# A change to a kernel

A Trainium2 kernel in Tile. Each change is traced through the code before it is run; then its result is given, and at the end why.

## The inputs

From the reference program:

~~~python
D_MODEL = 1024
BATCH = 1
SEQ = 512
DEPTH = 2
HEAD_DIM = 64
N_HEADS = D_MODEL // HEAD_DIM
MIX_WIDTH = N_HEADS * HEAD_DIM
NSA_HEADS = N_HEADS // 2
NSA_KV = 2
NSA_GROUP = NSA_HEADS // NSA_KV
FOX_HEADS = N_HEADS // 4
SB_HEADS = N_HEADS - NSA_HEADS - FOX_HEADS
ROPE_DIM = HEAD_DIM // 4
ROPE_THETA = 500000.0
CMP_LEN = 32
CMP_STRIDE = 16
CMP_HIDDEN = 2 * HEAD_DIM
SEL_LEN = 64
SEL_TOPN = 16
WINDOW = 512
FORCE_SCORE = 1.0e4
Q_BLOCK = 128
SEL_Q_BLOCK = 64
N_GROUPS = 4
EXPERTS_PER_GROUP = 8
N_EXPERTS = N_GROUPS * EXPERTS_PER_GROUP
EXPERT_TOPK = 2
D_EXPERT = D_MODEL // 2
MOE_CHUNK = 256
EPS = 1e-6
NEG = -1e30
KV_W = NSA_KV * HEAD_DIM
IN_SIZES = (NSA_HEADS * HEAD_DIM, KV_W, KV_W, KV_W, KV_W, KV_W, KV_W, NSA_HEADS * 3,
            FOX_HEADS * HEAD_DIM, FOX_HEADS * HEAD_DIM, FOX_HEADS * HEAD_DIM, FOX_HEADS,
            SB_HEADS * HEAD_DIM, SB_HEADS * HEAD_DIM, SB_HEADS * HEAD_DIM)
D_IN = sum(IN_SIZES)
_drawn_inputs = setup_inputs
def setup_inputs(seed: int = 0) -> dict:
    key = jax.random.key(seed)
    ks = jax.random.split(key, 24)
    L, D = DEPTH, D_MODEL
    def nrm(k, shape, s):
        return s * jax.random.normal(k, shape, jnp.float32)
    return {
        'x': nrm(ks[0], (BATCH, SEQ, D), 1.0),
        'c': nrm(ks[1], (BATCH, D), 1.0),
        'norm1_g': 1.0 + nrm(ks[2], (L, D), 0.02),
        'norm2_g': 1.0 + nrm(ks[3], (L, D), 0.02),
        'ada_w': nrm(ks[4], (L, D, 6 * D), 0.5 * D ** -0.5),
        'ada_b': nrm(ks[5], (L, 6 * D), 0.02),
        'w_in': nrm(ks[6], (L, D, D_IN), D ** -0.5),
        'b_forget': 2.0 + nrm(ks[7], (L, FOX_HEADS), 0.1),
        'cmp_pos_k': nrm(ks[8], (L, CMP_LEN, HEAD_DIM), 0.1),
        'cmp_w1_k': nrm(ks[9], (L, CMP_LEN * HEAD_DIM, CMP_HIDDEN), (CMP_LEN * HEAD_DIM) ** -0.5),
        'cmp_w2_k': nrm(ks[10], (L, CMP_HIDDEN, HEAD_DIM), CMP_HIDDEN ** -0.5),
        'cmp_pos_v': nrm(ks[11], (L, CMP_LEN, HEAD_DIM), 0.1),
        'cmp_w1_v': nrm(ks[12], (L, CMP_LEN * HEAD_DIM, CMP_HIDDEN), (CMP_LEN * HEAD_DIM) ** -0.5),
        'cmp_w2_v': nrm(ks[13], (L, CMP_HIDDEN, HEAD_DIM), CMP_HIDDEN ** -0.5),
        'out_norm_g': 1.0 + nrm(ks[14], (L, MIX_WIDTH), 0.02),
        'w_out': nrm(ks[15], (L, MIX_WIDTH, D), MIX_WIDTH ** -0.5),
        'router_group_w': nrm(ks[16], (L, D, N_GROUPS), D ** -0.5),
        'router_group_b': nrm(ks[17], (L, N_GROUPS), 0.01),
        'router_expert_w': nrm(ks[18], (L, D, N_EXPERTS), D ** -0.5),
        'router_expert_b': nrm(ks[19], (L, N_EXPERTS), 0.01),
        'expert_w1': nrm(ks[20], (L, N_EXPERTS, D, D_EXPERT), D ** -0.5),
        'expert_w3': nrm(ks[21], (L, N_EXPERTS, D, D_EXPERT), D ** -0.5),
        'expert_w2': nrm(ks[22], (L, N_EXPERTS, D_EXPERT, D), D_EXPERT ** -0.5),
        'final_g': 1.0 + nrm(ks[23], (D,), 0.02),
    }
def setup_inputs(seed=0):
    import zlib
    import numpy as np
    out = dict(_drawn_inputs(seed))
    spreads = {}
    factors = {'norm1_g': 4.274,
     'norm2_g': 3.572,
     'b_forget': 5.503,
     'cmp_pos_k': 8.0,
     'out_norm_g': 4.489,
     'router_group_b': 8.0,
     'router_expert_b': 7.085,
     'final_g': 2.903}
    for name, (base, spread) in spreads.items():
        noise = np.random.default_rng([zlib.crc32(name.encode()), seed]).standard_normal(out[name].shape)
        drawn = base * np.exp(spread * noise) if base else spread * noise
        out[name] = __import__('jax').numpy.asarray(drawn.astype(out[name].dtype))
    for name, factor in factors.items():
        out[name] = (out[name] * factor).astype(out[name].dtype)
    return out
~~~

## The kernel

This version passes the check below. Parts that the changes do not touch are left out, as marked.

~~~python
import math
from contextlib import ExitStack
import numpy as np
import concourse.bass as bass
import concourse.tile as tile
from concourse import mybir
from concourse.bass import ds
F32 = mybir.dt.float32
F32R = mybir.dt.float32r
BF = mybir.dt.bfloat16
I32 = mybir.dt.int32
AF = mybir.ActivationFunctionType
OP = mybir.AluOpType
AX = mybir.AxisListType.X
PSUM = bass.MemoryType.PSUM
D, S, L = 1024, 512, 2
NE, DE = 32, 512
EPS = 1e-6
NEG = -1e30
NK = D // 128
NT = S // 128
THETA = 500000.0
LOG_EXP = "natural_log_exp_and_others"
C_ID, C_SEL, C_PM, C_VALID, C_ONE, C_IOTA, C_I16, C_TOK, C_PART, CF_W = 0, 128, 129, 130, 131, 132, 197, 213, 217, 218
NOWHERE = 4096.0
R_COS, R_SIN, R_CCOS, R_CSIN, R_W = 0, 512, 1024, 1088, 1152
# ... lines 27 to 29 left out
MOD = {"sh1": 0, "sc1": 1, "g1": 2, "sh2": 3, "sc2": 4, "g2": 5}
def constants():
# ... lines 32 to 36 left out
    def tables(pos):
        ang = pos.astype(np.float32)[None, :] * inv[d % 8].astype(np.float32)[:, None]
        c, s = np.cos(ang), np.sin(ang)
        c[d >= 16] = 1.0
        s[d < 8] *= -1
        s[d >= 16] = 0.0
        return c, s
    tab = np.zeros((128, R_W), np.float32)
    tab[:, R_COS:R_COS + 512], tab[:, R_SIN:R_SIN + 512] = tables(np.arange(512))
    end = np.tile(np.arange(32) * 16 + 31, 2)
# ... lines 47 to 74 left out
HELD = 2
FREED = "r0 r2 r1 r5 t0 t1 r4 r3"
PT_K = 0, 1024, 1792, 2304
PT_W = 2560
BUFS = {"L": 10, "B": 4, "v": 1, "W": 8, "P": 4, "o": 6, "us": 4}
ROT = [i ^ 8 if i < 16 else i for i in range(32)]
ORDER = (
# ... lines 82 to 84 left out
UNITS = ("sb", "nsa", "fox")
LAST = (3, 2, 1, 0)
XTP = "pj"
MIX = "tab W o P us sm ss v cp cpt ada_s PT PTs"
class K:
    def __init__(self, ctx, tc, a, taps=None, layers=(0, 1), moe=True):
# ... lines 91 to 93 left out
        self.P = ctx.enter_context(tc.tile_pool(name="persist", bufs=1))
        self.R = ctx.enter_context(tc.tile_pool(name="rows", bufs=1, space=bass.MemoryType.DRAM))
        self.free = ["ring"] * RING
        self.ring = ctx.enter_context(tc.tile_pool(name="ring", bufs=RING))
        self.tiles, self.todo = {}, []
# ... lines 99 to 120 left out
    def loads(self, l):
        st = [s for s in self.steps(l) if s != ("lead", 1)]
        if ("lead", 0) in st:
            st.remove(("lead", 0))
            st.insert(4, ("v", 2))
        return st
# ... lines 127 to 170 left out
    def pump(self):
        wait = False
        for x in list(self.todo):
            key, src, shape = x
# ... lines 175 to 178 left out
            if slot is None:
                if own:
                    return
                wait = True
            elif own or not wait:
                self.todo.remove(x)
                self.free.remove(slot)
                self.load(slot, key, src, shape)
    def load(self, slot, key, src, shape):
        x = self.slot(slot, shape, "ring_" + "_".join(map(str, key)))
        load = self.nc.sync.dma_start(out=x, in_=src)
        if self.stay:
            self.tc.keep_in_program_order(load)
        self.tiles[key] = x, slot
        return load
    def early(self, behind=None):
        slots = FREED.split()
# ... lines 196 to 203 left out
        for s in slots:
            i = next(i for i, x in enumerate(self.todo) if (x[0] == once[s] if s in once else x[0] not in once.values()))
            load = self.load(s, *self.todo.pop(i))
            if behind is not None:
                self.tc.add_manual_dep(load.ins, behind.ins.name, mybir.DependencyInfo(
                    mybir.DependencyClass.Sync, mybir.DependencyReason.DATA), reason="behind the first tokens")
        self.stay = False
    def slot(self, slot, shape, name):
        pool, n = {"ring": (self.ring, RING), "B": (self.P, BUFS["B"])}.get(slot) or ((self.T if slot[0] == "t" else self.M), 1)
        return pool.tile(shape, F32, name=name, tag=slot, bufs=n)
    def get(self, *key):
        if key not in self.tiles:
            self.pump()
        return self.tiles[key][0]
    def done(self, *key):
        slot = self.tiles.pop(key)[1]
        if slot[0] != "t":
            self.free.append(slot)
        self.pump()
    def tap(self, name, ap):
        if name in self.taps:
            self.nc.sync.dma_start(out=self.taps[name], in_=ap)
    def ev(self, out, in_):
        self.flip ^= 1
        if self.flip:
            self.nc.scalar.copy(out, in_)
        else:
            self.nc.vector.tensor_copy(out, in_)
    def split(self, hi, lo, x, he=None, le=None):
        (he or self.nc.scalar.copy)(hi, x)
        (le or self.nc.vector).tensor_sub(lo, x, hi)
    def t4(self, tag, shape, dt, name):
        return (self.P if tag == "L" else self.M).tile(shape, dt, name=name, tag=tag, bufs=BUFS[tag])
    def bank(self, name="bank"):
        if self.nb == 8:
            tag = "up" if name == "up" else "b"
        else:
            tag = "T" if name in ("T", "Sc", "hn", "lg", "cmp_p", "cmp_q", "cmp_r") else "pj"
        return self.ps.tile([128, 512], F32, name=name, tag=tag, bufs={"b": 6, "up": 2, "T": 2, "pj": 2}[tag])
    def banks2(self, name):
        return self.ps.tile([128, 2, 512], F32, name=name, tag="S", bufs=2)
    def run(self):
# ... lines 246 to 248 left out
        self.cT = P.tile([128, NK], F32, name="cT")
        nc.gpsimd.dma_start(out=self.cT, in_=a["c"])
        self.x = P.tile([128, NT, D], F32, name="x")
        self.cf = P.tile([128, CF_W], F32, name="cf")
# ... lines 253 to 256 left out
        self.sa = P.tile([128, L, A_W], F32, name="sa")
        nc.gpsimd.dma_start(out=self.sa, in_=a["sa"])
        self.consts()
        self.mods = {l: P.tile([128, 32], F32, name=f"mods{l}") for l in self.layers}
        for l in self.layers:
            self.layer = l
            with ExitStack() as c:
                self.M = c.enter_context(self.tc.tile_pool(name=f"mix{l}", bufs=1, reuse_waits="tile"))
                self.ps = c.enter_context(self.tc.tile_pool(name=f"mps{l}", bufs=1, space=PSUM, reuse_waits="tile"))
                self.nb = 4
                self.mixer()
            if self.moe_on:
                with ExitStack() as c:
                    self.M = c.enter_context(self.tc.tile_pool(name=f"moe{l}", bufs=1, reuse_waits="tile"))
                    self.ps = c.enter_context(self.tc.tile_pool(name=f"eps{l}", bufs=1, space=PSUM, reuse_waits="tile"))
# ... lines 272 to 275 left out
    def consts(self):
        nc, P, a = self.nc, self.P, self.a
        self.ones_bf = P.tile([128, 128], BF, name="ones_bf")
        nc.vector.memset(self.ones_bf, 1.0)
        self.ident = self.cf[:, C_ID:C_ID + 128]
        self.eps = P.tile([128, 1], F32, name="eps")
        nc.vector.memset(self.eps, EPS)
        e = P.tile([128, NK], F32, name="silu_e")
        nc.scalar.activation(e, self.cT, AF.Exp, scale=-1.0)
        nc.vector.tensor_scalar_add(e, e, 1.0)
        nc.vector.reciprocal(e, e)
        nc.vector.tensor_mul(self.cT, self.cT, e)
    def late(self):
        nc, P, a = self.nc, self.P, self.a
        load = lambda out, in_: self.tc.keep_in_program_order(nc.sync.dma_start(out=out, in_=in_))
        self.cbf = P.tile([128, B_BLK], BF, name="cbf")
        self.cr = P.tile([128, CB_W - B_BLK], F32R, name="cr")
        for o, out in ((0, self.cbf), (B_BLK, self.cr)):
            w = out.shape[1]
            cb = self.t4("L", [128, w], F32, "cb")
            load(cb, a["cb"][:, o:o + w])
            nc.vector.tensor_copy(out, cb)
        self.smalls(self.layer, load)
        self.rows(self.layer, load)
    def rows(self, l, load=None):
        self.gr = self.P.tile([128, 512], F32, name="gr", tag="gr", bufs=1)
        for i in range(4):
            (load or self.nc.gpsimd.dma_start)(out=self.gr[32 * i:32 * i + 1, :], in_=self.a["adag"][l, i:i + 1, :])
    def smalls(self, l, load=None):
        load = load or self.nc.gpsimd.dma_start
        load(out=self.tab, in_=self.a["tab"])
        load(out=self.sm, in_=self.a["sm"][l])
    def ada(self, l, nm, c, how):
        nc = self.nc
        self.ada_flush()
        s = self.M.tile([128, 512], F32, name="ada_s", tag="ada_s", bufs=1)
# ... lines 312 to 342 left out
    def ada_flush(self):
        if self.pend:
            for f in self.bits:
                f()
            self.bits = []
            self.ada_sum(*self.pend)
            self.pend = None
# ... lines 350 to 370 left out
    def gate_rows(self, l, g, out):
        for c in range(2):
            i = 32 * ({"g1": 0, "g2": 2}[g] + c)
            p = self.bank("gb_p")
            self.nc.tensor.matmul(p, self.cf[i:i + 1, C_SEL:C_SEL + 1].to_broadcast([1, 128]), self.gr[i:i + 1, :], start=True, stop=True,
                                  tile_position=(i, 0))
            if g == "g1":
                self.ev(out[:, 512 * c:512 * c + 512], p)
            else:
                for b in range(2):
                    self.nc.scalar.copy(out[64 * b:64 * b + 64, b ^ c, :], p[64 * b:64 * b + 64, :])
    def rstd(self, t, junk, table=False):
        nc = self.nc
        ss = self.M.tile([128, 2], F32, name="ss", bufs=4)
        nc.scalar.activation(junk, self.x[:, t, :], AF.Square, accum_out=ss[:, 0:1])
        if table:
            self.tc.keep_in_program_order(nc.scalar.preload_act_table_set(LOG_EXP))
        nc.scalar.activation(ss[:, 1:2], ss[:, 0:1], AF.Ln, scale=1.0 / D, bias=self.eps)
        nc.scalar.activation(ss[:, 1:2], ss[:, 1:2], AF.Exp, scale=-0.5)
        return ss[:, 1:2]
    def add_to_x(self, p, t, c):
        x = self.x[:, t, 512 * c:512 * c + 512]
        self.nc.vector.tensor_add(x, x, p)
    def mixer(self):
# ... lines 395 to 399 left out
        for tag in MIX.split():
            if tag == "tab":
                self.tab = self.M.tile([128, R_W], F32, name="tab")
            elif tag == "sm":
                self.sm = self.M.tile([128, SM_W], F32, name="sm")
            else:
                n, b = {"cp": (128, 2), "cpt": (512, 1), "PTs": (PT_W, 1), "W": (512, BUFS["W"]), "P": (D, BUFS["P"]),
                        "v": (D, 1), "o": (512, BUFS["o"]), "us": (512, BUFS["us"]), "ss": (2, 4), "PT": (512, 2), "ada_s": (512, 1)}[tag]
                self.M.tile([128, n], F32, name="place", tag=tag, bufs=b)
# ... lines 409 to 435 left out
    def half(self, f):
        def go(*a):
            k = f.__name__, a
            if k not in self.halves:
                self.halves[k] = f(*a)
            next(self.halves[k], None)
        return go
    def go_on(self):
        todo, self.later = self.later, []
        for f in todo:
            f()
    def ln1(self, l):
# ... lines 448 to 451 left out
        hs = [self.P.tile([128, 2, 2, 512], F32R, name=f"h{k}", tag="B", bufs=BUFS["B"]) for k in range(NK // 2)]
# ... lines 453 to 458 left out
        def norm(pr):
            for t in (2 * pr, 2 * pr + 1):
                n1[t] = self.t4("P", [128, D], F32, "nrm")
                r = self.rstd(t, n1[t], first and t == 0)
                nc.vector.tensor_scalar_mul(n1[t], self.x[:, t, :], r)
        def turn(pr, kh):
            r = slice(256 * pr, 256 * pr + 256)
            for c in range(2):
# ... lines 467 to 472 left out
                for j, k in enumerate(ks):
                    A, B = mods[:, 8 + k:9 + k], mods[:, k:k + 1]
# ... lines 475 to 490 left out
    def us(self, shape=(128, 512), dt=F32):
        return self.M.tile(list(shape), dt, name="us", bufs=BUFS["us"])
    def split_qk(self, l, c, s, he=None, le=None):
        w = self.get("wqk", l, c)[:, s]
        parts = []
        for h in range(2):
            wh = self.t4("W", [128, 4, 128], F32R, "wh")
            wl = self.t4("W", [128, 4, 128], F32R, "wl")
            self.split(wh, wl, w[:, 4 * h:4 * h + 4, :], he=he, le=le or (self.nc.vector if l == self.layers[0] and c > 5 else self.nc.gpsimd))
            parts.append((wh, wl))
        if s:
            self.done("wqk", l, c)
        return parts
# ... lines 504 to 593 left out
    def gates(self, l):
# ... lines 595 to 603 left out
        g = M.tile([n, 512], F32, name="gT", tag="PT", bufs=2)
        nc.scalar.copy(g, p[:n, :])
        self.later.append(lambda: self.gates_end(g, n))
    def gates_end(self, g, n):
# ... lines 608 to 611 left out
        self.gp1 = M.tile([128, NT, 24], F32, name="gp1")
# ... lines 613 to 615 left out
        f, e = M.tile([4, 512], F32, name="fx", tag="PT", bufs=2), self.us((4, 512))
# ... lines 617 to 623 left out
        self.fr = self.P.tile([128, 512], F32R, name="fr", bufs=1)
# ... lines 625 to 628 left out
    def compress(self, l):
        nc, M, sm = self.nc, self.M, self.sm
        X = [self.t4("L", [128, 4, 8, 32], F32, f"X{h}") for h in range(2)]
# ... lines 632 to 648 left out
        e = M.tile([128, 128], F32, name="cmp_e", tag="cp", bufs=2)
# ... lines 650 to 655 left out
        h = M.tile([128, 128], F32, name="cmp_h", tag="cp", bufs=2)
# ... lines 657 to 666 left out
        u = M.tile([128, 64], F32, name="cmp_u")
        nc.scalar.copy(u, r[:, 0:64])
        self.cv = M.tile([128, 2, 64], F32, name="cv")
        nc.vector.tensor_copy(self.cv, r[:, 64:192].rearrange("p (g d) -> p g d", g=2))
        rot = M.tile([128, 64], F32, name="cmp_rot")
# ... lines 672 to 675 left out
        self.ck = M.tile([128, 2, 64], F32R, name="ck")
# ... lines 677 to 697 left out
    def transposed(self, p, i, o):
        pt = self.bank("T")
        n = 128 * (i + 1)
        for kt in range(i + 1):
            self.nc.tensor.transpose(pt[:, 128 * kt:128 * kt + 128], p[:, 128 * kt:128 * kt + 128], self.ident)
        self.ev(o[:, :n], pt[:, :n])
        return o
    def softmax(self, s, i, gate=None):
        nc, M = self.nc, self.M
        n = 128 * (i + 1)
        m = M.tile([128, 4], F32, name="sm_m", bufs=4)
# ... lines 709 to 720 left out
        pend, last = [], None
# ... lines 722 to 741 left out
    def turned(self, p, i, pts):
        for k in range(0, i + 1, 2):
            t = self.bank("T").rearrange("p (k b q) -> p k b q", k=2, b=2)
            ks = range(k, min(k + 2, i + 1))
            for kt in ks:
                for b in range(2):
                    self.nc.tensor.transpose(t[:, kt - k, b], p[:, b, 128 * kt:128 * kt + 128], self.ident)
            for kt in ks:
                n = 128 * (NT - kt)
                o = pts[:, PT_K[kt]:PT_K[kt] + 2 * n].rearrange("p (b q) -> p b q", b=2)
                self.ev(o[:, :, 128 * (i - kt):128 * (i - kt) + 128], t[:, kt - k])
    def summed(self, pts, v, more=None):
        o = self.bank("O")
        for kt in range(NT):
            n = 128 * (NT - kt)
            for b in range(2):
                self.nc.tensor.matmul(o[64 * b:64 * b + 64, 128 * kt:512], v(kt, b), pts[:, PT_K[kt] + n * b:PT_K[kt] + n * b + n],
                                      start=kt == 0, stop=kt == NT - 1 and more is None, skip_group_check=True,
                                      tile_position=(0, 64 * b))
        if more is not None:
            more(o)
        return o
    def stream(self):
        return self.M.tile([128, PT_W], F32, name="PTs", tag="PTs", bufs=1)
    def weighted(self, s, p, i, v, pts):
        pts = [self.transposed(p[:, b, :], i, pts[b]) for b in range(2)]
        for kt in range(i + 1):
            for b in range(2):
                self.nc.tensor.matmul(s[64 * b:64 * b + 64, 0, 0:128], v(kt, b), pts[b][:, 128 * kt:128 * kt + 128],
                                      start=kt == 0, stop=kt == i, skip_group_check=True, tile_position=(0, 64 * b))
        return s[:, 0, 0:128]
    def nsa(self, l):
        nc, M = self.nc, self.M
        cmp, o, pts = {}, {}, {}
        def score(s, pr, i, j):
            if pr % 2 == 0 and j == 0:
                if i == 0:
                    cmp[0] = M.tile([128, 512], F32, name="cpt", tag="cpt", bufs=1)
                self.nsa_cmp(pr, i, cmp[0])
            self.scores(s, i, self.Q[pr // 2, pr % 2], self.Kt[3, j], B_CAU)
            g = 6 * pr + 1 + j
            return self.softmax(s, i, self.gp1[:, i, g:g + 4:3])
        def out(s, p, pr, i, j):
            v = lambda kt, b: self.V[0][:, kt, 128 * j + 64 * b:128 * j + 64 * b + 64]
            cs = cmp[0]
            def compressed(O, r):
                for b in range(2):
                    h = 32 * (2 * (pr % 2) + b)
                    nc.tensor.matmul(O[64 * b:64 * b + 64, :], self.cv[h:h + 32, b, :], cs[h:h + 32, r],
                                     start=False, stop=True, skip_group_check=True, tile_position=(h, 64 * b))
            if pr < 3:
                if i == 0:
# ... lines 794 to 798 left out
                def end():
                    if j == 0:
                        o[0] = self.o32()
                        nc.scalar.copy(o[0], self.summed(pt, v, lambda O: compressed(O, slice(0, 512))))
                    else:
                        nc.vector.tensor_add(o[0], o[0], self.summed(pt, v))
                        self.head_norm(o[0], pr)
                return end
            if i == LAST[0] and j == 0:
                o[0] = self.O[3] = self.o32()
                pts[0] = self.stream().rearrange("p (n q) -> p n q", q=512)
            r = slice(128 * i, 128 * i + 128)
            c = o[0][:, r]
            O = self.weighted(s, p, i, v, [pts[0][:, 2 * j + b] for b in range(2)])
# ... lines 813 to 819 left out
    def nsa_cmp(self, pr, i, out):
        nc, M = self.nc, self.M
        s = self.bank("Sc")
        for b in range(2):
            q = self.Q[pr // 2, b]
            for j, (x, y) in enumerate(((0, 0), (0, 1), (1, 0))):
                nc.tensor.matmul(s[:, 64 * b:64 * b + 64], q[:, x, 128 * i:128 * i + 128], self.ck[:, y, :],
                                 start=b == 0 and j == 0, stop=False, skip_group_check=True)
        nc.tensor.matmul(s[:, :128], self.cbf[:, B_ID:B_ID + 128],
                         self.cbf[:, None, B_CMP + 32 * i:B_CMP + 32 * i + 32].to_broadcast([128, 4, 32]),
                         start=False, stop=True, skip_group_check=True)
        s3 = s[:, :128].rearrange("p (h n) -> p h n", h=4)
        m = M.tile([128, 8], F32, name="cm", bufs=2)
        nc.vector.tensor_reduce(m[:, 0:4], s3, AX, OP.max)
        p = M.tile([128, 4, 32], F32, name="cp", bufs=2)
# ... lines 835 to 842 left out
        def end():
            t = self.bank("T")
            nc.tensor.transpose(t[:, :128], p.rearrange("p h n -> p (h n)"), self.ident)
            nc.vector.tensor_copy(out[:, 128 * i:128 * i + 128], t[:, :128])
# ... lines 847 to 849 left out
        def out(s, p, pr, i):
            if i == 0:
                pts[0] = self.stream()
            self.turned(p, i, pts[0])
            if i < NT - 1:
                return
            pt, v = pts[0], self.V[1 if c == 4 else 2]
            def end():
                o = self.o32()
                self.nc.scalar.copy(o, self.summed(pt, lambda kt, b: v[:, kt, 128 * pr + 64 * b:128 * pr + 64 * b + 64]))
                self.head_norm(o, c + pr)
            return end
        return out
    def fox(self, l):
        def score(s, pr, i):
            self.scores(s, i, self.Q[4, pr], self.Kt[5, pr], B_CAU, fox=2 * pr)
            return self.softmax(s, i)
        return self.units([(pr, i) for pr in range(2) for i in range(NT)], score, self.pair_out(4))
# ... lines 868 to 886 left out
    def o32(self):
        return self.t4("o", [128, 512], F32, "o32")
    def head_norm(self, o, pr):
        nc, M = self.nc, self.M
        sq = M.tile([128, 512], F32, name="sq", tag="PT", bufs=2)
# ... lines 892 to 894 left out
        def end():
            p = self.bank("hn")
            for j in range(2):
                nc.tensor.matmul(p, self.cr[:, 0:128], hl[:, j, :], start=j == 0, stop=j == 1)
            nc.scalar.activation(sq, p, AF.Ln, bias=self.eps)
            nc.scalar.activation(sq, sq, AF.Exp, scale=-0.5)
            g = self.sm[:, S_ON + pr:S_ON + pr + 1]
            nc.vector.scalar_tensor_tensor(o, o, g, sq, op0=OP.mult, op1=OP.mult)
            self.tap(f"o{pr}", o)
            self.O[pr] = o
# ... lines 905 to 924 left out
    def split_o(self, k):
        oh = self.t4("L", [128, 2, 512], F32R, f"oh{k}")
        self.split(oh[:, 0, :], oh[:, 1, :], self.O[k])
        return oh
    def out_proj(self, l, ks):
        oh, parts = self.ready[ks]
        for k in ks:
            if k not in oh:
                oh[k] = self.split_o(k)
        for c in range(2):
            for t in range(NT):
                self.out_tile(t, c, oh, parts)
            yield
    def wo_parts(self, w):
        x = self.t4("W", [128, 512], F32R, "woh"), self.t4("W", [128, 512], F32R, "wol")
        self.split(*x, w, le=self.nc.gpsimd)
        return x
    def tail(self, l, n):
        if n not in self.tails:
            self.tails[n] = self.tail_steps(l, n)
        next(self.tails[n], None)
    def tail_steps(self, l, n):
# ... lines 947 to 966 left out
        for c in range(2):
            p = self.bank("po")
            nc.tensor.matmul(p, o, w[:, 512 * c:512 * c + 512], start=True, stop=True)
            self.add_to_x(p, i, c)
        if self.moe_on:
            yield
# ... lines 973 to 977 left out
    def out_tile(self, t, c, oh, parts):
        nc = self.nc
        p = self.bank("po")
        for n, k in enumerate(oh):
            for i, (x, y) in enumerate(((0, 0), (1, 0), (0, 1))):
                nc.tensor.matmul(p, oh[k][:, x, 128 * t:128 * t + 128], parts[k, c][y], start=n == 0 and i == 0,
                                 stop=n == len(oh) - 1 and i == 2)
        self.add_to_x(p, t, c)
    def router(self, l):
        nc, sm, mods = self.nc, self.sm, self.mods[l]
        self.ada_flush()
        p = self.bank("rb")
        for k in range(NK):
            nc.tensor.matmul(p[:, :36], mods[:, 16 + k:17 + k].to_broadcast([128, 128]),
                             sm[:, S_WR + 36 * k:S_WR + 36 * k + 36], start=k == 0, stop=k == NK - 1)
        b = sm[:, S_RB:S_RB + 36]
        nc.vector.tensor_add(b, b, p[:, :36])
        w = sm[:, S_WR:S_WR + 288].rearrange("p (k c) -> p k c", k=NK)
        nc.vector.tensor_mul(w, w, mods[:, 24:32, None].to_broadcast([128, NK, 36]))
    def moe(self):
# ... lines 998 to 1000 left out
        self.gb = self.M.tile([128, 2, 512], F32, name="gb2")
        for tag, shape in (("F", [128, 512]), ("sil", [128, 4, 64]), ("hT", [128, 4, 64])):
            self.M.tile(shape, F32, name="place", tag=tag, bufs=2)
        with self.tc.tile_pool(name=f"two{l}", bufs=1, reuse_waits="tile") as self.T:
# ... lines 1005 to 1011 left out
        with self.tc.tile_pool(name=f"rest{l}", bufs=1, reuse_waits="tile") as self.N:
# ... lines 1013 to 1031 left out
    def moe_parts(self, l, n):
        t = LAST[n]
        nx = self.nx.pop(t)
        self.nc.scalar.activation(nx, self.x[:, t, :], AF.Copy, scale=self.rs[t])
        self.nc.scalar.dma_start(out=self.rows_n[128 * t:128 * t + 128, :], in_=nx)
    def route_start(self):
        sc = lambda name, *shape: self.P.tile([128] + list(shape), F32, name=name)
        self.nx, self.rs = {}, {}
        self.rows_n = self.R.tile([S, D], F32, name=f"rows{self.layer}")
        self.lo = sc("lo", NT, 36)
        self.desc = sc("desc", 32)
        self.nc.vector.tensor_scalar(self.desc, self.cf[:, C_IOTA:C_IOTA + 32], -1.0, 32.0, op0=OP.mult, op1=OP.add)
        self.rg, self.rv, self.rk = sc("rg", NT), sc("rv", NT, 8), sc("rk", NT, 8)
        r4 = self.P.tile([128, 4, NT, 32], F32, name="r4", tag="fr", bufs=1)
        self.key, self.rank, self.wt, self.roh = r4[:, 0], r4[:, 1], r4[:, 2], r4[:, 3]
        self.sel = self.P.tile([128, NT, 32], BF, name="selb")
        self.cnt = sc("cnt", 32)
    def route_tile(self, t):
        nc = self.nc
# ... lines 1051 to 1065 left out
    def route(self):
        nc, M, sel = self.nc, self.M, self.sel
        sc = lambda name, *shape: M.tile([128] + list(shape), F32, name=name)
        p = self.bank("rank")
        for t in range(NT):
            us = [u for u in LAST if u <= t]
            for u in us:
                lhs = self.cbf[:, B_LT:B_LT + 128] if u == t else self.ones_bf
                nc.tensor.matmul(p[:, 32 * t:32 * t + 32], lhs, sel[:, u, :], start=t == 0, stop=u == us[-1],
                                 skip_group_check=True)
        for u in range(NT):
            nc.tensor.matmul(p[:, 128:160], self.ones_bf, sel[:, u, :], start=False, stop=u == NT - 1,
                             skip_group_check=True)
        nc.vector.scalar_tensor_tensor(self.rank, p[:, :128].rearrange("p (t e) -> p t e", t=NT), 1.0, sel,
                                       op0=OP.add, op1=OP.mult)
        nc.scalar.copy(self.cnt, p[:, 128:160])
        self.tap("rank", self.rank)
    def shares(self):
        nc = self.nc
        sc = lambda name, *shape: self.M.tile([128] + list(shape), F32, name=name)
        dg, d, e = sc("dg", NT, 4), sc("ld4", NT, 32), self.rv[:, :, 1:2]
        sg, r = sc("sg", NT, 1), sc("rr", NT, 1)
        keep = self.tc.keep_in_program_order
        keep(nc.vector.tensor_sub(dg, self.lo[:, :, :4], self.rg[:, :, None].to_broadcast([128, NT, 4])))
        keep(nc.vector.tensor_sub(e, e, self.rv[:, :, 0:1]))
        nc.scalar.activation(dg, dg, AF.Exp)
        nc.scalar.activation(e, e, AF.Exp)
# ... lines 1093 to 1101 left out
    def places(self):
        nc = self.nc
        q = self.bank("rankT")
        for t in range(NT):
            nc.tensor.transpose(q[0:32, 128 * t:128 * t + 128], self.rank[:, t, :], self.ident)
        self.rankT = self.N.tile([32, 512], F32R, name="rankT")
        nc.vector.tensor_copy(self.rankT, q[0:32, :])
    def chunks(self):
        nc, N, cf, cnt = self.nc, self.N, self.cf, self.cnt
        sc = lambda name, *shape: N.tile([128] + list(shape), F32, name=name)
        thr = sc("thr", 7)
        nc.vector.tensor_scalar_mul(thr, cf[:, C_IOTA + 1:C_IOTA + 8], 64.0)
        gt = N.tile([128, 32, 7], F32, name="gt", tag="us", bufs=BUFS["us"])
        nc.vector.tensor_tensor(gt, cnt[:, :, None].to_broadcast([128, 32, 7]), thr[:, None, :].to_broadcast([128, 32, 7]),
                                op=OP.is_gt)
        ex = sc("ex", 32)
        nc.vector.tensor_reduce(ex, gt, AX, OP.add)
        end = sc("end", 32)
        one = sc("one", 32)
        nc.vector.memset(one, 1.0)
        nc.vector.tensor_tensor_scan(end, one, ex, 0.0, OP.mult, OP.add)
        le = N.tile([128, 16, 32], F32, name="le", tag="us", bufs=BUFS["us"])
        i16 = cf[:, C_I16:C_I16 + 16]
        nc.vector.tensor_tensor(le, end[:, None, :].to_broadcast([128, 16, 32]), i16[:, :, None].to_broadcast([128, 16, 32]),
                                op=OP.is_le)
        ce, cs = sc("ce", 16), sc("cs", 16)
        nc.vector.tensor_reduce(ce, le, AX, OP.add)
        nc.vector.tensor_mul(le, le, ex[:, None, :].to_broadcast([128, 16, 32]))
        nc.vector.tensor_reduce(cs, le, AX, OP.add)
        nc.vector.tensor_sub(cs, i16, cs)
        self.cbase = sc("cbase", 16)
        nc.vector.tensor_scalar(self.cbase, cs, 64.0, 65.0, op0=OP.mult, op1=OP.add)
        nc.vector.tensor_scalar_min(ce, ce, 31.0)
        self.ci = N.tile([128, 17], I32, name="ci")
        nc.vector.tensor_copy(self.ci[:, 0:16], ce)
        nc.vector.tensor_copy(self.ci[:, 16:17], end[:, 31:32])
    def experts(self, l):
        nc, M = self.nc, self.M
        mods = self.mods[l][:, 16:32]
        G, XE, U, F, H, Y, ST = {}, {}, {}, {}, {}, {}, {}
        XR = [self.t4("L", [128, D], F32, f"xr{b}") for b in range(2)]
        small = self.t4("L", [128, 256], F32, "small")
        SC = small[:, 0:32]
        pieces = self.t4("L", [128, NT, 16, 8], BF, "pieces")
        index = M.tile([128, 16], I32, name="index")
# ... lines 1147 to 1150 left out
        nc.vector.tensor_copy(pieces[:, :, :, 1:2], self.cf[:, C_PART:C_PART + 1, None, None].to_broadcast([128, NT, 16, 1]))
        pe = self.tc.keep_in_program_order
        def tokens():
            wt = self.wt.rearrange("p t (e c) -> p t e c", c=2)
            rest = small[:, 128:256].rearrange("p (t e c) -> p t e c", t=NT, c=2)
            for i in range(3):
                x = pieces[:, :, :, 2 + 2 * i:4 + 2 * i]
                nc.vector.tensor_copy(x, wt if i == 0 else rest)
                if i < 2:
                    nc.vector.tensor_sub(rest, wt if i == 0 else rest, x)
        def onehot(pr):
            G[pr] = M.tile([128, NT, 2, 64], BF, name="G", tag="G", bufs=3)
            nc.vector.tensor_tensor(G[pr], self.rank[:, :, 2 * pr:2 * pr + 2, None].to_broadcast([128, NT, 2, 64]),
                                    self.cf[:, None, None, C_IOTA + 1:C_IOTA + 65].to_broadcast([128, NT, 2, 64]), op=OP.is_equal)
        def locate(pr, a=0, b=8):
            p = self.bank("wc")
            for t in LAST:
                pe(nc.tensor.matmul(p[:, a:b], G[pr][:, t].rearrange("p e s -> p (e s)"), pieces[:, t, pr, a:b],
                                    start=t == LAST[0], stop=t == LAST[-1]))
            if a == 0:
                nc.vector.tensor_scalar(index[:, pr:pr + 1], p[:, 0:1], p[:, 1:2], NOWHERE, op0=OP.add, op1=OP.add)
            if b == 8:
                for c in range(2):
                    r = slice(64 * c, 64 * c + 64)
                    nc.vector.tensor_reduce(SC[r, 2 * pr + c:2 * pr + c + 1], p[r, 2 + c:8:2], AX, OP.add)
        def gather(pr):
            return nc.gpsimd.indirect_dma_start(out=XR[pr % 2], out_offset=None, in_=self.rows_n[:, :],
                                                in_offset=bass.IndirectOffsetOnAxis(ap=index[:, pr:pr + 1], axis=0),
                                                bounds_check=S - 1, oob_is_err=False)
        def turn(pr, h):
            if h == 0:
                XE[pr] = self.t4("L", [128, NK, 128], F32, "xeT")
            p = self.bank("xg")
            for k in range(4):
                pe(nc.tensor.transpose(p[:, 128 * k:128 * k + 128], XR[pr % 2][:, 512 * h + 128 * k:512 * h + 128 * k + 128],
                                       self.ident))
            for i in range(4):
                k = 4 * h + i
                nc.scalar.activation(XE[pr][:, k, :], p[:, 128 * i:128 * i + 128], AF.Identity,
                                     scale=mods[:, 8 + k:9 + k], bias=mods[:, k:k + 1])
        def up(e):
            pr, o = divmod(e, 2)
            p = U[e] = self.bank("up")
            for h in range(4):
                w = self.get("w13", l, e, h)
                for kk in range(2):
                    k = 2 * h + kk
                    for b in range(2):
                        pe(nc.tensor.matmul(p[64 * b:64 * b + 64, :], XE[pr][:, k, 64 * o:64 * o + 64], w[:, b if o else 1 - b, kk, :],
                                            start=k == 0, stop=k == 7, skip_group_check=True, tile_position=(0, 64 * b)))
                self.done("w13", l, e, h)
            if e == 0:
# ... lines 1203 to 1205 left out
            F[e] = M.tile([128, 512], F32, name="F", tag="F", bufs=2)
            nc.scalar.activation(F[e], p, AF.Copy, scale=SC[:, e:e + 1])
        def act(e):
            p = self.bank("fT")
            for f in range(4):
                pe(nc.tensor.transpose(p[:, 128 * f:128 * f + 128], F[e][:, 128 * f:128 * f + 128], self.ident))
            p3 = p.rearrange("p (f s) -> p f s", f=4)
            s = M.tile([128, 4, 64], F32, name="sil", tag="sil", bufs=2)
            a, b = (0, 64) if e % 2 else (64, 0)
            nc.scalar.activation(s, p3[:, :, a:a + 64], AF.Silu)
            H[e] = M.tile([128, 4, 64], F32, name="hT", tag="hT", bufs=2)
            nc.vector.tensor_mul(H[e], s, p3[:, :, b:b + 64])
        def down(e, then=None):
            p = self.bank("down")
            pr, o = divmod(e, 2)
            if o == 0:
                Y[pr] = [self.t4("L", [128, 2, 512], F32R, nm) for nm in ("Yh", "Yl")]
            for f in range(4):
                w = self.get("w2", l, e, f // 2)
                for b in range(2):
                    c = b ^ o
                    pe(nc.tensor.matmul(p[64 * b:64 * b + 64, :], H[e][:, f, :], w[:, f % 2, 512 * c:512 * c + 512],
                                        start=f == 0, stop=f == 3, skip_group_check=True, tile_position=(0, 64 * b)))
                if f % 2:
                    self.done("w2", l, e, f // 2)
                if f == 0 and then is not None:
                    act(then)
            return p
        def down_out(e, p):
            pr, o = divmod(e, 2)
            y = self.N.tile([128, 512], F32, name="us", bufs=BUFS["us"])
            nc.vector.tensor_mul(y, p, self.gb[:, o, :])
            for b in range(2):
                r, c = slice(64 * b, 64 * b + 64), b ^ o
                self.split(Y[pr][0][r, c, :], Y[pr][1][r, c, :], y[r, :])
        def places(pr, c):
            p = self.bank("sb")
            o = B_E32 - B_BLK + 32 * c + 2 * pr
            w = self.N.tile([32, 2, 64], F32R, name="rsel", bufs=2)
            nc.vector.tensor_copy(w, self.cr[0:32, o:o + 2, None].to_broadcast([32, 2, 64]))
            pe(nc.tensor.matmul(p, w.rearrange("p a b -> p (a b)"), self.rankT, start=True, stop=True))
            s = self.N.tile([128, 512], F32R, name="S", bufs=4)
            nc.vector.tensor_scalar(s, p, self.cf[:, C_PM:C_PM + 1], None, op0=OP.is_equal)
            ST[pr, c] = s
        def scatter(pr, tiles):
            for t in tiles:
                for c in range(2):
                    p = self.bank("sc")
                    for j in range(2):
                        pe(nc.tensor.matmul(p, ST[pr, c][:, 128 * t:128 * t + 128], Y[pr][j][:, c, :], start=j == 0, stop=j == 1))
                    self.add_to_x(p, t, c)
        self.limit = True
        for pr in range(3):
            onehot(pr)
            locate(pr, 0, 2)
            if pr < 2:
                first = gather(pr)
            if pr == 0:
                self.early(first)
        self.shares()
        tokens()
        turn(0, 0)
        turn(0, 1)
        gather(2)
        for e in range(NE):
            pr, o = divmod(e, 2)
            up(e)
            if pr < 15:
                turn(pr + 1, o)
                if o and pr < 13:
                    gather(pr + 3)
            if o == 0 and pr < 13:
                locate(pr + 3)
                if pr < 12:
                    onehot(pr + 4)
            if e > 1:
                places((e - 2) // 2, o)
            if e == 0:
                act(0)
                continue
            p = down(e - 1, e)
            if e == 1:
                yield
                self.places()
            if e == 3:
                self.chunks()
            if e > 2:
                scatter((e - 3) // 2 if o else (e - 4) // 2, (0, 1) if o else (2, 3))
            down_out(e - 1, p)
        p = down(NE - 1)
        scatter(14, (2, 3))
        down_out(NE - 1, p)
        places(15, 0)
        places(15, 1)
        self.overflow(l)
        z = self.N.tile([128, 1], F32, name="z")
        nc.scalar.copy(z, self.x[:, 0, 0:1])
        self.tc.keep_in_program_order(nc.scalar.preload_act_table_set(LOG_EXP))
        scatter(NE // 2 - 1, range(NT))
        self.limit = False
        self.tap("x2", self.x)
    def overflow(self, l):
        nc, M, a = self.nc, self.M, self.a
        mods = self.mods[l][:, 16:32]
        n = nc.values_load(self.ci[0:1, 16:17], min_val=0, max_val=15)
        with self.tc.For_i(0, n, 1) as i:
            e = nc.values_load(self.ci[0:1, ds(i, 1)], engines=[mybir.EngineType.SP, mybir.EngineType.DVE],
                               min_val=0, max_val=31)
            r = M.tile([128, NT, 2], F32, name="ov_r")
            nc.vector.tensor_scalar(r[:, :, 0:1], self.rank[:, :, ds(e, 1)], self.cbase[:, ds(i, 1)], None, op0=OP.subtract)
            nc.vector.tensor_copy(r[:, :, 1:2], self.wt[:, :, ds(e, 1)])
            G = self.t4("L", [128, NT, 2, 64], F32, "ov_G")
            rows = [self.t4("L", [128, D], F32, "ov_n") for _ in range(NT)]
            for t in range(NT):
# ... lines 1320 to 1322 left out
                                        self.cf[:, None, C_IOTA:C_IOTA + 64].to_broadcast([128, 2, 64]), op=OP.is_equal)
            p = self.bank("wc")
            for t in range(NT):
                nc.tensor.matmul(p[64:128, 0:1], G[:, t, 0, :], r[:, t, 1:2], start=t == 0, stop=t == NT - 1,
                                 tile_position=(0, 64))
            sc = M.tile([128, 4], F32, name="wsc", bufs=2)
            nc.vector.memset(sc[0:64, 0:1], 1.0)
            nc.vector.tensor_copy(sc[64:128, 0:1], p[64:128, 0:1])
            xe = M.tile([128, NK, 64], F32, name="ov_x", tag="F", bufs=2)
            for k in range(NK):
                p = self.bank("xg")
                for t in range(NT):
                    nc.tensor.matmul(p[:, 0:64], rows[t][:, 128 * k:128 * k + 128], G[:, t, 0, :],
                                     start=t == 0, stop=t == NT - 1)
                nc.scalar.activation(xe[:, k, :], p[:, 0:64], AF.Identity, scale=mods[:, 8 + k:9 + k], bias=mods[:, k:k + 1])
            p = self.bank("up")
            for h in range(4):
                w = self.slot(f"r{h}", [128, 2, 2, 512], "ov_w")
                nc.sync.dma_start(out=w, in_=a["expert_w13"][l][ds(e, 1), h].rearrange("o p b k n -> p (o b) k n"))
                for b in range(2):
                    for kk in range(2):
                        k = 2 * h + kk
                        nc.tensor.matmul(p[64 * b:64 * b + 64, :], xe[:, k, :], w[:, b, kk, :], start=k == 0, stop=k == 7,
                                         skip_group_check=True, tile_position=(0, 64 * b))
            f = M.tile([128, 512], F32, name="F", bufs=2)
            nc.scalar.activation(f, p, AF.Copy, scale=sc[:, 0:1])
            p = self.bank("fT")
            for k in range(4):
                nc.tensor.transpose(p[:, 128 * k:128 * k + 128], f[:, 128 * k:128 * k + 128], self.ident)
            p3 = p.rearrange("p (f s) -> p f s", f=4)
            s = M.tile([128, 4, 64], F32, name="sil", bufs=2)
            nc.scalar.activation(s, p3[:, :, 0:64], AF.Silu)
            hT = M.tile([128, 4, 64], F32, name="hT", bufs=2)
            nc.vector.tensor_mul(hT, s, p3[:, :, 64:128])
            p = self.bank("down")
            for k in range(4):
                if k % 2 == 0:
                    w = self.slot(f"r{4 + k // 2}", [128, 2, D], "ov_w")
                    nc.sync.dma_start(out=w, in_=a["expert_w2"][l][ds(e, 1), k // 2].rearrange("o p k n -> p (o k) n"))
                for b in range(2):
                    nc.tensor.matmul(p[64 * b:64 * b + 64, :], hT[:, k, :], w[:, k % 2, 512 * b:512 * b + 512],
                                     start=k == 0, stop=k == 3, skip_group_check=True, tile_position=(0, 64 * b))
            y = M.tile([128, 512], F32, name="ov_y", tag="F", bufs=2)
            nc.vector.tensor_mul(y, p, self.gb[:, 0, :])
            p = self.bank("ST")
            for t in range(NT):
                nc.tensor.transpose(p[:, 128 * t:128 * t + 128], G[:, t].rearrange("p a s -> p (a s)"), self.ident)
            st = self.N.tile([128, 512], F32, name="ov_st", tag="us", bufs=BUFS["us"])
            nc.vector.tensor_copy(st, p)
            for t in range(NT):
                for c in range(2):
                    r = slice(64 * c, 64 * c + 64)
                    p = self.bank("sc")
                    nc.tensor.matmul(p, st[r, 128 * t:128 * t + 128], y[r, :], start=True, stop=True, tile_position=(64 * c, 0))
                    self.add_to_x(p, t, c)
    def final(self):
        nc = self.nc
        with self.tc.tile_pool(name="fin", bufs=1, reuse_waits="tile") as self.M:
            fg = self.M.tile([128, D], F32, name="fg")
            nc.gpsimd.dma_start(out=fg, in_=self.a["fg"])
            for t in range(NT):
                o = self.M.tile([128, D], F32, name="fo", bufs=4)
                r = self.rstd(t, o)
                for c in range(2):
                    h = slice(512 * c, 512 * c + 512)
                    nc.vector.scalar_tensor_tensor(o[:, h], self.x[:, t, h], r, fg[:, h], op0=OP.mult, op1=OP.mult)
                    nc.sync.dma_start(out=self.a["out"][128 * t:128 * t + 128, h], in_=o[:, h])
def layout(i):
    g = {k: np.asarray(v) for k, v in i.items()}
    cf, tab, cb = constants()
    r = {"x": g["x"].reshape(S, D), "c": np.ascontiguousarray(g["c"].reshape(NK, 128).T), "cf": cf, "tab": tab, "cb": cb}
    r["expert_w2"] = np.ascontiguousarray(g["expert_w2"].reshape(L, NE, 2, 2, 128, D).transpose(0, 1, 2, 4, 3, 5))
    for n in ("cmp_w1_k", "cmp_w1_v"):
        r[n] = np.ascontiguousarray(g[n].reshape(L, 16, 128, 128).transpose(0, 2, 1, 3))
    r["ada_w"] = np.ascontiguousarray(g["ada_w"].reshape(L, 2, 4, 128, 12, 512).transpose(0, 4, 1, 3, 2, 5))
    w13 = np.stack([g["expert_w1"], g["expert_w3"]], axis=2).reshape(L, NE, 2, 4, 2, 128, DE)
    r["expert_w13"] = np.ascontiguousarray(w13.transpose(0, 1, 3, 5, 2, 4, 6))
    w = g["w_in"].reshape(L, NK, 128, -1)
# ... lines 1401 to 1406 left out
    on = np.concatenate([pairs(g["out_norm_g"][:, :512], 1), g["out_norm_g"][:, 512:]], axis=1)
# ... lines 1408 to 1415 left out
    bf[:, 0:4, 0] = g["b_forget"]
    pe = lambda v: v.reshape(L, 16, 128).transpose(0, 2, 1)
    wr = np.concatenate([g["router_group_w"], g["router_expert_w"]], axis=-1)
    ab = g["ada_b"].reshape(L, 6, 1024)
    r["sm"] = np.ascontiguousarray(np.concatenate([
        col(on),
        rep(g["router_group_b"]), rep(g["router_expert_b"]), bf,
        pe(g["cmp_pos_k"]), pe(g["cmp_pos_v"]),
        wr.reshape(L, 8, 128, 36).transpose(0, 2, 1, 3).reshape(L, 128, 288),
        g["cmp_w2_k"], g["cmp_w2_k"], g["cmp_w2_v"], wx], axis=-1))
# ... lines 1426 to 1429 left out
    r["fg"] = np.ascontiguousarray(np.broadcast_to(g["final_g"][None], (128, D)))
    assert r["sm"].shape[-1] == SM_W and r["sa"].shape[-1] == A_W
    return r
def kernel(**inputs):
    import concourse.bacc as bacc
    from concourse.bass_utils import run_bass_kernel_spmd
    nc = bacc.Bacc("TRN2", target_bir_lowering=False, num_devices=1)
    arrays, args = {}, {}
    for name, v in layout(inputs).items():
        arrays["in_" + name] = v
        args[name] = nc.dram_tensor("in_" + name, v.shape, F32, kind="ExternalInput").ap()
    args["out"] = nc.dram_tensor("out_x", (S, D), F32, kind="ExternalOutput").ap()
# ... lines 1442 to 1446 left out
~~~

## The check

Each version is built for the chip and then run in the instruction-level simulator with its race detector on. The run must end, and the outputs must be finite and agree with the reference within bounds. A version can fail by a data race, a semaphore race, a deadlock, NaN or inf, wrong values, a read of memory that it has not written, or a refusal by the build. The simulator fills memory that was never written with NaN and refuses most reads of bytes that still belong to an earlier tile. Tile gives a tile its slot at its first write; tiles of one tag take their slots in the order in which the code first writes them, while other ready work may be reordered; a deadlock over slots is found when the kernel is built. The race detector takes semaphore waits and drains, with what follows from them, as order. Queue order serves between TensorE's matmuls and transposes, except in the row-tile case below; on another engine it does not order a compute instruction's write after an earlier compute instruction's read, whatever the distance. It also counts as data races, when nothing orders them, two engines on one PSUM bank and 32-partition quadrant, reads included; two matmuls from different row tiles of one tiling mode into one bank and quadrant; and two Pool instructions in which different Q7 cores both read or both write the same 16 partitions, the cores being counted from each operand's start partition. A wait on an engine's compute instruction covers its earlier compute instructions. Most reads of SBUF or PSUM bytes last written under another tensor's name are refused, padding included.

## Change 1, to the kernel above

~~~diff
--- before.py
+++ after.py
@@ -1247,13 +1247,17 @@
             s = self.N.tile([128, 512], F32R, name="S", bufs=4)
             nc.vector.tensor_scalar(s, p, self.cf[:, C_PM:C_PM + 1], None, op0=OP.is_equal)
             ST[pr, c] = s
-        def scatter(pr, tiles):
+        def scatter(pr, tiles, keep=False, into=None):
+            ps = {}
             for t in tiles:
                 for c in range(2):
-                    p = self.bank("sc")
+                    p = ps[t, c] = into[t, c] if into else self.bank("up" if keep else "sc")
                     for j in range(2):
-                        pe(nc.tensor.matmul(p, ST[pr, c][:, 128 * t:128 * t + 128], Y[pr][j][:, c, :], start=j == 0, stop=j == 1))
-                    self.add_to_x(p, t, c)
+                        pe(nc.tensor.matmul(p, ST[pr, c][:, 128 * t:128 * t + 128], Y[pr][j][:, c, :],
+                                            start=j == 0 and not into, stop=j == 1 and not keep, skip_group_check=True))
+                    if not keep:
+                        self.add_to_x(p, t, c)
+            return ps
         self.limit = True
         for pr in range(3):
             onehot(pr)
@@ -1280,6 +1284,9 @@
                     onehot(pr + 4)
             if e > 1:
                 places((e - 2) // 2, o)
+            if e == NE - 1:
+                places(15, 0)
+                places(15, 1)
             if e == 0:
                 act(0)
                 continue
@@ -1289,19 +1296,18 @@
                 self.places()
             if e == 3:
                 self.chunks()
-            if e > 2:
+            if 2 < e < NE - 1:
                 scatter((e - 3) // 2 if o else (e - 4) // 2, (0, 1) if o else (2, 3))
             down_out(e - 1, p)
-        p = down(NE - 1)
-        scatter(14, (2, 3))
-        down_out(NE - 1, p)
-        places(15, 0)
-        places(15, 1)
+        down_out(NE - 1, down(NE - 1))
+        scatter(14, (0, 1, 2))
+        last = scatter(14, (3,), keep=True)
         self.overflow(l)
         z = self.N.tile([128, 1], F32, name="z")
         nc.scalar.copy(z, self.x[:, 0, 0:1])
         self.tc.keep_in_program_order(nc.scalar.preload_act_table_set(LOG_EXP))
-        scatter(NE // 2 - 1, range(NT))
+        scatter(NE // 2 - 1, (0, 1, 2))
+        scatter(NE // 2 - 1, (3,), into=last)
         self.limit = False
         self.tap("x2", self.x)
     def overflow(self, l):
@@ -1335,7 +1341,7 @@
                     nc.tensor.matmul(p[:, 0:64], rows[t][:, 128 * k:128 * k + 128], G[:, t, 0, :],
                                      start=t == 0, stop=t == NT - 1)
                 nc.scalar.activation(xe[:, k, :], p[:, 0:64], AF.Identity, scale=mods[:, 8 + k:9 + k], bias=mods[:, k:k + 1])
-            p = self.bank("up")
+            p = self.bank("ov_up")
             for h in range(4):
                 w = self.slot(f"r{h}", [128, 2, 2, 512], "ov_w")
                 nc.sync.dma_start(out=w, in_=a["expert_w13"][l][ds(e, 1), h].rearrange("o p b k n -> p (o b) k n"))
~~~

### Trace

1. Hunks in diff order.
   - Hunk 1: `scatter` gains `keep` and `into`. It touches PSUM tags "b" and "up", the start/stop flags, `skip_group_check` and the DVE add into `self.x`, and it returns a dict keyed (t, c).
   - Hunk 2: at e = 31, `places(15, 0)` and `places(15, 1)` move in front of `down(30, 31)`. It touches tags "rsel" (bufs 2), "S" (bufs 4) and bank "sb".
   - Hunk 3: the scatter in the loop is skipped at e = 31. After the loop come `down_out(31, down(31))`, `scatter(14, (0, 1, 2))`, a kept `scatter(14, (3,))`, overflow, `scatter(15, (0, 1, 2))`, and `scatter(15, (3,), into=last)`.
   - Hunk 4: the loop body of overflow asks for bank "ov_up" instead of "up".

2. Coverage of the sums. Scatters in the loop at odd e take `(e - 3) // 2` with tiles (0, 1); at even e they take `(e - 4) // 2` with (2, 3).
   - e = 3 gives pair 0 (0, 1) and e = 4 gives pair 0 (2, 3).
   - e = 17 gives pair 7 (0, 1) and e = 18 gives pair 7 (2, 3).
   - e = 29 gives pair 13 (0, 1) and e = 30 gives pair 13 (2, 3).
   - e = 31 would have given pair 14 (0, 1) and is now skipped by `if 2 < e < NE - 1`.

   After the loop, pair 14 covers 0, 1, 2 and 3 (the last one held). Pair 15 covers 0, 1, 2 and then 3 on top of the held banks. Each (pair, tile, c) is multiplied exactly once. The held ones reach `x` once, through the single `add_to_x` of the `into` call, because `if not keep` withholds the first add. The set is complete.

3. Flags. In an ordinary call `into` is None, so `not into` is True: j = 0 has start True, j = 1 has start False, and stop is True at j = 1. That equals the old form. In the kept call j = 0 starts, j = 1 accumulates, and neither stops. In the last call `into` is a dict with two keys and therefore truthy, so start is False for both j and stop is True at j = 1. The keys are (3, 0) and (3, 1), which are the ones `into[t, c]` asks for.

   The Trainium skill's PSUM page says that a matmul without `first_mm` adds where the written-bit is set, and that `last_mm` has no observable effect. The kept j = 0 matmul writes all 128 partitions and 512 columns of its bank, so every bit there is set. The sum becomes S14·Y14 + S15·Y15, as needed.

4. Could anything clear those bits or overwrite those banks before the last call? The Trainium skill says that `first_mm` clears the whole 2 KiB bank on the quadrants written, so another tile in that bank would do harm. `bank` for nb == 8 gives `tag = "up" if name == "up" else "b"`, with 6 slots for "b" and 2 for "up". The assignment of nb for the expert phase is in left-out lines, but the tag "up" with bufs 2 exists only on that branch.

   The held tiles are the two "up" slots. Between hold and finish the code asks for "wc", "xg", "ov_up", "fT", "down", "ST" and "sc" in overflow and "sc" in `scatter(15, (0, 1, 2))`. All are tag "b". With the old name "up", the loop body would have needed a third "up" slot while both were held; hunk 4 removes that request, and no other printed "up" request falls in the interval.

5. Are the two "up" slots free when the kept call writes? U[30] and U[31] are the last users. Each is read by `nc.scalar.activation(F[e], p, AF.Copy, scale=SC[:, e:e + 1])` inside `up(e)`. No printed line reads U afterwards, and those activations depend only on earlier matmuls and on `SC`. PE writes wait for the releases, and the ACT read does not wait on PE's later work. No cycle forms.

6. Does "ov_up" among the six "b" slots starve? In the loop body "wc" is read by a DVE copy, then each "xg" by an ACT activation. "ov_up" is then held over sixteen matmuls and read by the activation into f, before "fT" is requested. At most a few banks are live together, and no request occurs while six unread ones are held. The `tile_position=(0, 64 * b)` matmuls into "ov_up" are column tiles of one row position, as they were.

   The row-tiled "sc" matmuls, with `tile_position=(64 * c, 0)`, get a separate tile per (t, c). A reused slot is written only after the DVE add that read the previous matmul. Two row tiles are therefore never in flight in one bank.

7. S slots with the moved `places`. The first writes run (13,0) at e = 28, (13,1) at e = 29, (14,0) at e = 30, then (14,1), (15,0), (15,1) at e = 31. With four slots, (14,1) takes the slot of (12,1), (15,0) that of (13,0), and (15,1) that of (13,1).

   The last readers of ST[13, *] are `scatter(13, (2, 3))` at e = 30, which stands earlier in the kept PE order. Question: does that scatter wait on anything later? It reads Y[13], written by `down_out(27)` at e = 28, and its banks free through DVE adds. Nothing from e = 31 is needed. ST[14, 0], [14, 1], [15, 0] and [15, 1] then occupy exactly four slots to the end, with no fifth request.

8. "rsel" has two slots and now three requests in a row. The third `w` waits for the matmul of `places(14, 1)`, which needs only its own `w`, `rankT` and a bank. The "sb" bank of each is read by the DVE `tensor_scalar` that makes S. The order is copy, matmul, compare, three times, and it proceeds. `rankT` was written at e = 1 by `self.places()`. `self.cr` and `C_PM` are constants read by the same expressions as before.

9. Operands held longer. Y[14] is written by `down_out(28)` and `down_out(29)`, at e = 29 and 30, and read by scatters that end before overflow. Y[15] is first written by `down_out(30)` at e = 31, completed by `down_out(31)`, and read after overflow. Both halves r, c are filled: o = 0 and o = 1 with b = 0, 1 cover all four (half, c) blocks.

   Tag "L" has ten slots. Across overflow only Yh and Yl of pair 15 stay live, and the loop body needs five (`ov_G` and four rows). Two plus five leaves room, even counting Y[14] until its matmuls end.

10. Order on `x` and across the loop. Overflow may add to `x[:, 3]` while the pair-14 contribution still sits in PSUM. Addition is commutative up to fp32 rounding, and the DVE adds are on tracked tiles. `z` reads `x[:, 0, 0:1]`, which is tile 0; pair 14 for tile 0 is already added, and z serves only to place the table load.

    The held banks are touched by PE before and after the loop and by DVE only after the last matmul, so no two engines meet there. PE against PE is full-array with K = 128 and in queue order. A trip count of zero leaves the banks unchanged too.

11. The left-out parts of `overflow`, `moe` and `run` do not show how the pool closes, but the printed code holds no tile past `scatter(15, (3,), into=last)`. The riskiest new access is the accumulate after the dynamic loop into the two "up" banks. It is closed by `p = self.bank("ov_up")` together with the tag rule in `bank`, and by the kept j = 0 matmul with start True over the whole bank. The S count of exactly four is closed by `scatter(13, (2, 3))` at e = 30. No fault was found, so the forecast is that the version passes.

Verdict before the run: it passes the check (chance of passing: 88 in 100).

### Result

The version passed the check. It also gave the right result on a Trainium2 chip.

## Why change 1 passed

A near version deadlocked:

~~~text
DeadlockException: Deadlock detected!
Tile fr_8052 (needed by I-8053, InstMemset from kernel.py::625) is waiting for a slot of tag 'fr' (without tag= or offset=, a tile's tag is its name) of pool 'persist' (bufs=1); all of that tag's slots are held by r4_3763.
Tile wc_7206 (needed by I-7167, BassTileLoopBlock from kernel.py::1317) is waiting for a slot of tag 'b' of pool 'eps0' (bufs=6); only 4 of that tag's slots are held (by sc_7141, sc_7144, sc_7147, sc_7150), but this control-flow block can't start until as many are free as its body uses.
If the tiles on a line above must be live at the same time, raise bufs= for their tag or give some of them another tag.
[cut]
~~~

From that version to this one:

~~~diff
--- before.py
+++ after.py
@@ -1252,5 +1252,5 @@
             for t in tiles:
                 for c in range(2):
-                    p = ps[t, c] = into[t, c] if into else self.bank("sc")
+                    p = ps[t, c] = into[t, c] if into else self.bank("up" if keep else "sc")
                     for j in range(2):
                         pe(nc.tensor.matmul(p, ST[pr, c][:, 128 * t:128 * t + 128], Y[pr][j][:, c, :],
@@ -1301,12 +1301,12 @@
             down_out(e - 1, p)
         down_out(NE - 1, down(NE - 1))
-        scatter(14, (0, 1))
-        open_ = scatter(14, (2, 3), keep=True)
+        scatter(14, (0, 1, 2))
+        last = scatter(14, (3,), keep=True)
         self.overflow(l)
         z = self.N.tile([128, 1], F32, name="z")
         nc.scalar.copy(z, self.x[:, 0, 0:1])
         self.tc.keep_in_program_order(nc.scalar.preload_act_table_set(LOG_EXP))
-        scatter(NE // 2 - 1, (0, 1))
-        scatter(NE // 2 - 1, (2, 3), into=open_)
+        scatter(NE // 2 - 1, (0, 1, 2))
+        scatter(NE // 2 - 1, (3,), into=last)
         self.limit = False
         self.tap("x2", self.x)
@@ -1342,5 +1342,5 @@
                                      start=t == 0, stop=t == NT - 1)
                 nc.scalar.activation(xe[:, k, :], p[:, 0:64], AF.Identity, scale=mods[:, 8 + k:9 + k], bias=mods[:, k:k + 1])
-            p = self.bank("up")
+            p = self.bank("ov_up")
             for h in range(4):
                 w = self.slot(f"r{h}", [128, 2, 2, 512], "ov_w")
~~~

The easiest break is holding PSUM banks open across the dynamic loop in `overflow`. In the near version the kept call drew four "sc" tiles, (2, 0), (2, 1), (3, 0) and (3, 1), from tag 'b' and kept them for `into=open_`. The message names sc_7141, sc_7144, sc_7147 and sc_7150 as holders. Its rule decides the case: this control-flow block cannot start until as many slots of tag 'b' are free as its body uses. With bufs=6 two were free, and the body asks for "wc", "xg", "fT", "down", "ST" and "sc" from that tag. The holders are finished only after the loop, so nothing moves. The fr_8052 line is likely a consequence: the loop reads `self.rank` and `self.wt`, which live in the r4 tile.

The passing version holds only (3, 0) and (3, 1). `self.bank("up" if keep else "sc")` puts them in the two "up" slots, and `p = self.bank("ov_up")` sends the body's own "up" request to "b". The body therefore asks for no held tag, and once the adds have read pair 14's other "sc" tiles all six "b" slots can be free. The sum itself survives because the kept j = 0 matmul has start True and the later ones accumulate.

The trace in hindsight. Step 4 decided it: the two held tiles fill "up", and hunk 4 removes the body's only request for that tag. Step 6 is incomplete: it tests "b" request by request inside the body, while the message states that the block cannot start until the slots its body uses are free. That also holds here, since no "b" slot stays held across the loop. The recount of step 7 (S slots) and of step 9 (two plus five of ten "L" slots) agrees with the code. The result settles the doubts about "rsel", S and the banks. Step 4 leaned on the left-out assignment of nb, and step 11 on the left-out end of `moe`.

To carry over. When an accumulation is kept open across a dynamic loop, check that, before the loop can start, the held tiles leave free, in each tag, as many slots as the tiles first written in its body use. Putting them under a tag that the body never requests meets this.
